# A change to a kernel

A Trainium2 kernel in Tile. Each change is traced through the code before it is run; then its result is given, and at the end why.

## The inputs

From the reference program:

~~~python
D_MODEL = 1024
BATCH = 1
SEQ = 512
DEPTH = 1
GRID_W = 64
CTX_LEN = 256
CONV_WIDTH = D_MODEL // 2
RET_HEADS = 4
RET_HEAD_DIM = (D_MODEL - CONV_WIDTH) // RET_HEADS
RET_WIDTH = RET_HEADS * RET_HEAD_DIM
MIX_WIDTH = CONV_WIDTH + RET_WIDTH
RET_CHUNK = 128
ROPE_BASE = 10000.0
N_EXPERTS = 16
EC_CAPACITY_FACTOR = 2
D_EXPERT = 2 * D_MODEL
RMS_EPS = 1e-6
GN_EPS = 1e-6
SPLITS = (CONV_WIDTH, CONV_WIDTH, CONV_WIDTH, RET_WIDTH, RET_WIDTH, RET_WIDTH, RET_WIDTH)
IN_COLS = sum(SPLITS)
SPLIT_IDX = tuple(int(s) for s in np.cumsum(SPLITS)[:-1])
kernel_name = "hybrid_conv_retention_ec_moe_dit"
_drawn_inputs = setup_inputs
def setup_inputs(seed: int = 0) -> dict:
    key = jax.random.key(seed)
    ks = jax.random.split(key, 22)
    f32 = jnp.float32
    def nrm(k, shape, scale):
        return jax.random.normal(k, shape, f32) * scale
    decay_base = jnp.log(2.0 ** (5.0 + jnp.arange(RET_HEADS, dtype=f32)) - 1.0)
    return {
        "x": nrm(ks[0], (BATCH, SEQ, D_MODEL), 1.0),
        "c": nrm(ks[1], (BATCH, D_MODEL), 1.0),
        "ctx": nrm(ks[2], (BATCH, CTX_LEN, D_MODEL), 1.0),
        "c_ctx": nrm(ks[3], (D_MODEL,), 1.0),
        "w_ada": nrm(ks[4], (DEPTH, D_MODEL, 6 * D_MODEL), 0.5 * D_MODEL ** -0.5),
        "b_ada": nrm(ks[5], (DEPTH, 6 * D_MODEL), 0.02),
        "pre_mix_g": 1.0 + nrm(ks[6], (DEPTH, D_MODEL), 0.05),
        "post_mix_g": 1.0 + nrm(ks[7], (DEPTH, D_MODEL), 0.05),
        "pre_ffn_g": 1.0 + nrm(ks[8], (DEPTH, D_MODEL), 0.05),
        "post_ffn_g": 1.0 + nrm(ks[9], (DEPTH, D_MODEL), 0.05),
        "w_in": nrm(ks[10], (DEPTH, D_MODEL, IN_COLS), D_MODEL ** -0.5),
        "conv_w": nrm(ks[11], (DEPTH, 3, CONV_WIDTH), 3.0 ** -0.5),
        "conv_b": nrm(ks[12], (DEPTH, CONV_WIDTH), 0.02),
        "ret_decay_logit": decay_base[None, None, :] + nrm(ks[13], (DEPTH, 2, RET_HEADS), 0.1),
        "ret_norm_g": 1.0 + nrm(ks[14], (DEPTH, RET_WIDTH), 0.05),
        "w_out": nrm(ks[15], (DEPTH, MIX_WIDTH, D_MODEL), MIX_WIDTH ** -0.5),
        "w_router": nrm(ks[16], (DEPTH, D_MODEL, N_EXPERTS), D_MODEL ** -0.5),
        "b_router": nrm(ks[17], (DEPTH, N_EXPERTS), 0.01),
        "w_gate": nrm(ks[18], (DEPTH, N_EXPERTS, D_MODEL, D_EXPERT), D_MODEL ** -0.5),
        "w_up": nrm(ks[19], (DEPTH, N_EXPERTS, D_MODEL, D_EXPERT), D_MODEL ** -0.5),
        "w_down": nrm(ks[20], (DEPTH, N_EXPERTS, D_EXPERT, D_MODEL), D_EXPERT ** -0.5),
    }
def setup_inputs(seed=0):
    import zlib
    import numpy as np
    out = dict(_drawn_inputs(seed))
    spreads = {}
    factors = {'post_ffn_g': 3.822, 'conv_b': 3.106, 'b_router': 3.761}
    for name, (base, spread) in spreads.items():
        noise = np.random.default_rng([zlib.crc32(name.encode()), seed]).standard_normal(out[name].shape)
        drawn = base * np.exp(spread * noise) if base else spread * noise
        out[name] = __import__('jax').numpy.asarray(drawn.astype(out[name].dtype))
    for name, factor in factors.items():
        out[name] = (out[name] * factor).astype(out[name].dtype)
    return out
~~~

## The kernel

This version passes the check below. Parts that the changes do not touch are left out, as marked.

~~~python
import sys
from collections import deque
from contextlib import ExitStack
import numpy as np
import concourse.bass as bass
import concourse.tile as tile
from concourse import mybir
from concourse._compat import with_exitstack
F32 = mybir.dt.float32
F32R = mybir.dt.float32r
BF16 = mybir.dt.bfloat16
AF = mybir.ActivationFunctionType
# ... lines 13 to 15 left out
D = 1024
N = 512
NB = N // 128
M = 256
MB = M // 128
KC = D // 128
H = 4
HD = 128
E = 16
CAP = 64
F = 2048
GW = 64
SLOTW = 2048
KSCALE = float(HD) ** -0.5
_COLS = {}
_NCOL = 0
# ... lines 32 to 38 left out
class Plan:
    def __init__(self):
        self.on, self.shift, self.ops = True, 0.0, []
        self.writes, self.reads, self.banks, self.masks = {}, {}, set(), {}
        self.code, self.made, self.given = {}, [], 0
        self.free = {"PE": 0.0, "ACT": 0.0, "DVE": 0.0, "POOL": 0.0, "SP": 1.6}
# ... lines 45 to 70 left out
    def note(self, eng, method, real, args, kw, line):
# ... lines 72 to 80 left out
        o.n, o.eng, o.line = len(self.ops), eng, line
# ... lines 82 to 84 left out
        o.after = {}
# ... lines 86 to 113 left out
        self.ops.append(o)
    def cost(self, o, eng, method, outs, ins, args, kw):
        def width(ap):
            n = 1
            for s in ap.shape[1:]:
# ... lines 119 to 122 left out
        if eng == "PE":
# ... lines 124 to 126 left out
            elif kw.get("tile_position") is not None:
                o.us = 0.07
            elif ins[-1].dtype == F32R:
# ... lines 130 to 132 left out
        elif eng == "ACT":
            func = next((a for a in args if isinstance(a, AF)), None)
# ... lines 135 to 138 left out
            if "accum_out" in kw:
                o.us += 0.19
        elif eng == "DVE":
# ... lines 142 to 151 left out
            if "accum_out" in kw:
                o.us += 0.1
        elif eng == "POOL":
            o.us = 0.1 + 0.0025 * n
            o.port = True
        else:
            size = 4 * n * outs[0].shape[0]
            o.us, o.lag = size / 410e3, 2.1
    def order(self):
        ops, free = self.ops[self.given:], self.free
        for o in ops:
            o.next, o.left = [], 0
        ready = {e: [] for e in free}
        for o in ops:
            for q in o.after.values():
                if q.n < self.given:
                    o.ready = max(o.ready, self.lands(q, o))
                else:
                    o.left += 1
                    q.next.append(o)
            if not o.left:
                ready[o.eng].append(o)
        made = []
        while True:
            best = None
            for e, waiting in ready.items():
                for o in waiting:
                    s = max(free[e], o.ready)
# ... lines 180 to 183 left out
                    if best is None or (s, o.rank) < best[0]:
                        best = (s, o.rank), o
            if best is None:
                break
            o = best[1]
            o.at = best[0][0]
            ready[o.eng].remove(o)
            free[o.eng] = o.end = o.at + o.us
            if o.port:
                self.port = o.end
            if o.table is not None:
                self.table = o.table
            made.append(o)
            for q in o.next:
                q.left -= 1
                q.ready = max(q.ready, self.lands(o, q))
                if not q.left:
                    ready[q.eng].append(q)
        assert len(made) == len(ops)
# ... lines 203 to 205 left out
    def lands(q, o):
        return q.end + (q.lag if q.eng != o.eng or q.eng == "SP" else 0.0)
# ... lines 208 to 213 left out
        if line not in self.code:
            self.code[line] = compile("\n" * (line - 1) + "f(*a, **k)", "kernel.py", "exec")
        exec(self.code[line], {"f": getattr(real, method), "a": args, "k": kw})
class _Rank:
    def __init__(self, plan, shift, least):
        self.plan, self.new = plan, (shift, least)
    def __enter__(self):
        self.kept = self.plan.shift, self.plan.least
        self.plan.shift, self.plan.least = self.new
    def __exit__(self, *_):
        self.plan.shift, self.plan.least = self.kept
class _Engine:
    def __init__(self, plan, name, real):
        self.plan, self.name, self.real = plan, name, real
    def __getattr__(self, method):
        plan, real = self.plan, self.real
        def run(*args, **kw):
            if plan.on:
                plan.note(self.name, method, real, args, kw, sys._getframe(1).f_lineno)
            else:
                kw.pop("us", None)
                return plan.give(real, method, args, kw, sys._getframe(1).f_lineno)
# ... lines 236 to 242 stand in the diff
        ("PE", nc.tensor), ("ACT", nc.scalar), ("DVE", nc.vector), ("POOL", nc.gpsimd), ("SP", nc.sync))]
    ctx.enter_context(tc.manual_schedule())
    mm = PE.matmul
    MUL, ADD, SUB = ALU.mult, ALU.add, ALU.subtract
    const_pool = ctx.enter_context(tc.tile_pool(name="const", bufs=1))
    arena = ctx.enter_context(tc.tile_pool(name="arena", bufs=1))
    mix_sb, mix_ps = ExitStack(), ExitStack()
    tmpp = mix_sb.enter_context(tc.tile_pool(name="mixtmp", bufs=1))
    pp = mix_ps.enter_context(tc.tile_pool(name="mixps", bufs=1, space=PSUM))
    def known(t):
        plan.writes[t.tensor.name], plan.reads[t.tensor.name] = [], []
        return t
    class const:
        @staticmethod
        def tile(*a, **k):
            return known(const_pool.tile(*a, **k))
    def view(t, shape, dtype=F32):
        n = 1
        for s in shape[1:]:
            n *= s
        a = t[0:shape[0], 0:n]
        if dtype != F32:
            a = a.bitcast(dtype)
        if len(shape) == 3:
            a = a.rearrange("p (a b) -> p a b", a=shape[1])
        elif len(shape) == 4:
            a = a.rearrange("p (a b c) -> p a b c", a=shape[1], b=shape[2])
        return a
    slots = {}
    def slot(i, shape, dtype=F32):
        return view(slots[i], shape, dtype)
    def anew(*which):
        for i in which:
            slots[i] = known(arena.tile([128, SLOTW], F32, tag=f"slot{i}", name=f"slot{i}"))
    anew(*range(15))
    places = {}
    for tag, width, bufs in (("rope", 1152, 1), ("crow", 1024, 1), ("rtmp", 1024, 1), ("qk", 1024, 1), ("kc", 256, 1),
# ... lines 280 to 283 left out
        places[tag] = [known(tmpp.tile([128, width], F32, tag=f"{tag}{i}", name=tag)) for i in range(bufs)]
    turns = dict.fromkeys(places, 0)
    def tmp(tag, shape, dtype=F32):
        p = places[tag]
        turns[tag] += 1
        return view(p[(turns[tag] - 1) % len(p)], shape, dtype)
# ... lines 290 to 292 left out
    def hbank(shape=(128, 512)):
        turn_w[0] += 1
        return view(banks[(turn_w[0] - 1) % 5], shape)
    def bank(shape=(128, 512), at=None):
        if at is None:
            at = turn_m[0] % 3
            turn_m[0] += 1
        return view(banks[5 + at], shape)
    def load(i, shape, src):
        t = slot(i, shape)
        SP.dma_start(out=t, in_=src)
        return t
    sm = const.tile([128, _NCOL], F32, name="sm")
    rope = view(places["rope"][0], [128, 6, 192])
    crow = places["crow"][0]
# ... lines 308 to 310 left out
    def l_ada(i, at):
        ada[i] = load(at, [128, KC, 256], ada_d[i])
    def l_head(g, h, s):
        whead[g, h] = load(s, [128, 4, 512], wh_d[g, :, 4 * h:4 * h + 4])
    def l_part(h, q, s):
        t = whead[0, h] = slot(s, [128, 4, 512])
        SP.dma_start(out=t[:, 2 * q:2 * q + 2], in_=wh_d[0, :, 4 * h + 2 * q:4 * h + 2 * q + 2])
    def l_conv(g, h, s):
        wconv[g, h] = load(s, [128, 4, 384], wc_d[g, :, 4 * h:4 * h + 4])
    SP.dma_start(out=sm, in_=sm_d)
    for b in range(NB):
        SP.dma_start(out=xs0[b // 2][:, b % 2], in_=x_d[b * 128:(b + 1) * 128])
# ... lines 323 to 325 left out
    for b in range(MB):
        SP.dma_start(out=cxt[:, b], in_=ctx_d[b * 128:(b + 1) * 128])
# ... lines 328 to 331 left out
    def col(name):
        a, b = _COLS[name]
        return sm[:, a:b]
    ident = col("ident")
    wr = col("w_r").rearrange("p (k e) -> p k e", k=KC)
    mhalf = const.tile([128, 8], F32, name="mhalf")
    DVE.memset(mhalf, -0.5)
    warm = mhalf[:, 7:8]
    def rsqrt(out, ms, eps, ms2=None):
        if ms2 is None:
            DVE.tensor_scalar(out, ms, eps, None, op0=ADD)
        else:
            DVE.tensor_scalar(out, ms, ms2, eps, op0=ADD, op1=ADD)
        POOL.tensor_tensor(out, out, mhalf[:, :out.shape[1]], op=ALU.pow, us=0.45 + 0.15 * out.shape[1])
    crep = const.tile([128, KC, 32], F32, name="crep")
    ACT.activation(warm, mhalf[:, 0:1], AF.Silu)
# ... lines 348 to 350 left out
    DVE.tensor_scalar(b1, col("b_ada")[:, 8:16], 1.0, None, op0=ADD)
# ... lines 352 to 354 left out
    def decay_logs():
        lt = tmp("gate", [128, 4, 8])
        DVE.scalar_tensor_tensor(lt[:, 0], col("lam"), -1.0, col("lam"), op0=MUL, op1=ALU.max)
        ACT.activation(lt[:, 1], lt[:, 0], AF.Exp, scale=-1.0)
        DVE.tensor_scalar(lt[:, 2], lt[:, 1], 2.0, None, op0=ADD)
# ... lines 360 to 362 left out
        DVE.tensor_scalar(lt[:, 3], lt[:, 2], 2.0 / 17.0, 2.0 / 15.0, op0=MUL, op1=ADD)
# ... lines 364 to 375 left out
        POOL.iota(rel, [[1, 896]], base=-384, channel_multiplier=-1, allow_small_or_imprecise_dtypes=True, us=0.9)
# ... lines 377 to 391 left out
    idx = const.tile([128, NB, E], F32, name="idx")
# ... lines 393 to 396 left out
        ps = bank()
# ... lines 398 to 421 left out
        ACT.activation(hi, ps, AF.Identity, scale=sc1[:, k, s:s + 1], bias=sh1[:, k, s:s + 1])
# ... lines 423 to 425 left out
        ps = bank()
# ... lines 427 to 430 left out
        ps = bank()
# ... lines 432 to 434 left out
    def split_w(w):
        hi, lo = tmp("whi", [128, w.shape[1]], F32R), tmp("wlo", [128, w.shape[1]], F32R)
# ... lines 437 to 439 left out
    class Head:
# ... lines 441 to 444 left out
        def chunk(self, k):
            hi, lo = split_w(whead[self.g, k // 4][:, k % 4])
            xh, xl = hxh[k // 4][:, k % 4], hxl[k // 4][:, k % 4]
            first, last = k == 0, k == KC - 1
# ... lines 449 to 454 left out
            hi, lo = hi[:, 128:384], lo[:, 128:384]
# ... lines 456 to 460 left out
        def out(self):
            self.qk = qk = tmp("qk", [128, NB, 256])
            self.kc = kc = tmp("kc", [128, MB, 128])
            self.gate = tmp("gate", [128, NB, 128])
            rt = tmp("rtmp", [128, NB, 2, 128])
            self.v = v = [tmp(f"v{s}", [128, 6, 128], F32R) for s in range(2)]
            cos, sin = rope[:, :, 0:64], rope[:, :, 64:192]
            for b in range(NB):
                p = self.ph[b]
                ACT.copy(v[0][:, 2 + b], p[:, 256:384])
                ACT.activation(self.gate[:, b], p[:, 384:512], AF.Silu)
                q4 = p[:, 0:256].rearrange("p (z h e) -> p z h e", z=2, h=2)
                sn = sin[:, 2 + b].rearrange("p (h e) -> p h e", h=2).unsqueeze(1).to_broadcast([128, 2, 2, 64])
                DVE.tensor_tensor(rt[:, b].rearrange("p z (h e) -> p z h e", h=2), q4[:, :, ::-1], sn, MUL)
                DVE.tensor_tensor(qk[:, b].rearrange("p (a e) -> p a e", a=4), p[:, 0:256].rearrange("p (a e) -> p a e", a=4),
                                  cos[:, 2 + b].unsqueeze(1).to_broadcast([128, 4, 64]), MUL)
                DVE.tensor_tensor(v[1][:, 2 + b], p[:, 256:384], v[0][:, 2 + b].bitcast(F32), SUB)
            DVE.tensor_tensor(qk, qk, rt.rearrange("p b z e -> p b (z e)"), ADD)
            pc = self.pc
            ACT.copy(v[0][:, 0:2], pc[:, :, 128:256])
            k4 = pc[:, :, 0:128].rearrange("p b (h e) -> p b h e", h=2)
            o4 = kc.rearrange("p b (h e) -> p b h e", h=2)
            r4 = rt[:, 0:2, 0].rearrange("p b (h e) -> p b h e", h=2)
            DVE.tensor_tensor(r4, k4[:, :, ::-1], sin[:, 0:2].rearrange("p b (h e) -> p b h e", h=2), MUL)
            DVE.tensor_tensor(o4, k4, cos[:, 0:2].unsqueeze(2).to_broadcast([128, 2, 2, 64]), MUL)
            DVE.tensor_tensor(v[1][:, 0:2], pc[:, :, 128:256], v[0][:, 0:2].bitcast(F32), SUB)
            DVE.tensor_tensor(kc, kc, rt[:, 0:2, 0], ADD)
            return self
    mixt = {}
    def retention(hd):
        h, qk, kc, gate, v = hd.g, hd.qk, hd.kc, hd.gate, hd.v
        dl, dc, _ = decays[h]
        qt = [tmp(f"qt{s}", [128, N], F32R) for s in range(2)]
        kt = [tmp(f"kt{s}", [128, 6, 128], F32R) for s in range(2)]
        ps = bank(at=0)
# ... lines 496 to 499 left out
        for at, lo, n, src in ((1, 2, NB, lambda b: qk[:, b, 128:256]), (2, 0, MB, lambda b: kc[:, b])):
# ... lines 501 to 506 left out
        def scores(j, at):
# ... lines 508 to 511 left out
            hi, lo = tmp("shi", [128, N], F32R), tmp("slo", [128, N], F32R)
# ... lines 513 to 517 left out
        def values(j, start, stop):
            hi, lo = sc[j]
# ... lines 520 to 523 left out
        py = bank(at=2)
# ... lines 525 to 531 left out
        ps = bank((128, NB, 128), 0)
# ... lines 533 to 544 left out
        ps = bank(at=1)
# ... lines 546 to 548 left out
        hi, lo = mixt["r"][0][:, h], mixt["r"][1][:, h]
        ACT.mul(hi, ps, g)
        DVE.scalar_tensor_tensor(lo, ps, g, hi.bitcast(F32), op0=MUL, op1=SUB)
    def conv(g):
        ps = [hbank() for _ in range(3)]
        for k in range(KC):
            hi, lo = split_w(wconv[g, k // 4][:, k % 4])
# ... lines 556 to 565 left out
        ACT.activation(y, u, AF.Identity, scale=cw[:, 4 + g:5 + g], bias=col("conv_b")[:, g:g + 1])
# ... lines 567 to 570 left out
        hi, lo = mixt["c"][0][:, g], mixt["c"][1][:, g]
# ... lines 572 to 575 left out
    for _ in range(6):
        mm(banks[4], zero[:, 0:128], zero, start=True, stop=True)
    with plan.rank(1e6):
        for _ in range(16):
# ... lines 580 to 610 left out
    ring = deque((7, 6, 8))
    def weights(g, f):
        for h in range(2):
            f(g, h, ring[0])
            ring.rotate(-1)
# ... lines 616 to 618 left out
    anew(11, 12, 13, 14)
    mixt = {"c": (slot(11, [128, H, N], F32R), slot(12, [128, H, N], F32R)),
            "r": (slot(13, [128, H, N], F32R), slot(14, [128, H, N], F32R))}
    for g in range(H):
        with plan.rank(-1e5):
            hd.out()
        if g == H - 1:
            ACT.activation(warm, hd.gate[:, NB - 1, 0:1], AF.Exp, scale=0.0)
# ... lines 627 to 647 left out
    for j, i in enumerate((9, 10, ring[0], ring[1])):
        wo_raw.append(slot(i, [128, 2, D]))
        for s in range(2):
            SP.dma_start(out=wo_raw[j][:, s], in_=wo_d[128 * wo_rows[2 * j + s]:128 * wo_rows[2 * j + s] + 128])
    def wo_split(j, eng):
        wo.append([slot(i, [128, 2, D], F32R) for i in wo_at[j]])
        for s in range(2):
            t, hi, lo = wo_raw[j][:, s], wo[j][0][:, s], wo[j][1][:, s]
            ACT.copy(hi, t)
            eng.tensor_tensor(lo, t, hi.bitcast(F32), SUB)
    for j in range(3):
        wo_split(j, DVE if j else POOL)
    def wo_mm(dst, b, i, hf):
        row = wo_rows[i]
        src = mixt["c"] if row < 4 else mixt["r"]
        s = slice(128 * b, 128 * b + 128)
        ah, al = src[0][:, row % 4, s], src[1][:, row % 4, s]
        c = slice(512 * hf, 512 * hf + 512)
        wh, wl = wo[i // 2][0][:, i % 2, c], wo[i // 2][1][:, i % 2, c]
        mm(dst, ah, wh, start=(i == 0), stop=False)
        mm(dst, ah, wl, start=False, stop=False)
        mm(dst, al, wh, start=False, stop=(i == 7))
# ... lines 670 to 672 left out
    rb = const.tile([128, E], F32, name="rb")
# ... lines 674 to 676 left out
    DVE.tensor_tensor(m, m, col("b_ada")[:, 16:48], ADD)
    DVE.tensor_tensor(v1, mods[:, 0], col("post_mix"), MUL)
    DVE.tensor_tensor(v2, mods[:, 3], col("post_ffn"), MUL)
    DVE.scalar_tensor_tensor(s2, mods[:, 2], 1.0, col("pre_ffn"), op0=ADD, op1=MUL)
    ps = bank()
    for k in range(KC):
        mm(ps[:, 0:E], sh2[:, k:k + 1].to_broadcast([128, 128]), wr[:, k], start=(k == 0), stop=(k == KC - 1))
    DVE.tensor_tensor(rb, ps[:, 0:E], col("b_r"), ADD)
    for hf in range(2):
        ps = bank()
        for k in range(4):
            PE.transpose(ps[:, 128 * k:128 * k + 128], v1[:, 4 * hf + k:4 * hf + k + 1].to_broadcast([128, 128]), ident)
        ACT.copy(vbc[:, 512 * hf:512 * hf + 512], ps)
    po = [hbank() for _ in range(4)]
    for i in range(6):
        for b, hf in ((1, 1), (0, 0), (0, 1), (1, 0)):
            wo_mm(po[2 * b + hf], b, i, hf)
    plan.flush()
    anew(9, 10)
    free = deque()
    pending = deque()
    held = set()
    moe_slots = {}
    class Piece:
        def __init__(self, shape, srcs):
            self.shape, self.srcs, self.t, self.i = shape, srcs, None, None
        def load(self):
            self.i = i = free.popleft()
            if i in moe_slots:
                self.t = moe_slots[i](self.shape)
            else:
                anew(i)
                self.t = slot(i, self.shape)
            for sel, src in self.srcs:
                SP.dma_start(out=self.t if sel is None else self.t[:, sel], in_=src)
        def done(self):
            if self.i not in held:
                free.append(self.i)
                pump()
    def pump():
        while pending and free:
            pending.popleft().load()
    def queue(shape, srcs):
        p = Piece(shape, srcs)
        pending.append(p)
        return p
    wgate, wup, wdown = [], [], []
    for e in range(E):
        wgate.append([queue([128, F], [(None, wg_d[e, 128 * k:128 * k + 128])]) for k in range(8)])
        wup.append([queue([128, F], [(None, wu_d[e, 128 * k:128 * k + 128])]) for k in range(8)])
        if e < E - 1:
            if e == 0:
                late = pending.pop()
            wdown.append([queue([128, 2, D], [(None, wd_d[e, 256 * k:256 * k + 256].rearrange("(c p) d -> p c d", c=2))])
                          for k in range(8)])
# ... lines 732 to 741 stand in the diff
    for b in range(NB):
        SP.dma_start(out=xp[:, b], in_=x_d[128 * b:128 * b + 128])
    for i in ("a0", "a1", "zx", "b0", "b1", "hh"):
        moe_slots[i] = lambda shape, i=i: moe.tile(shape, F32, tag=i, name=i)
    held.update(("a0", "a1", "zx", "hh"))
    pm = {0: po[0:2], 1: po[2:4]}
    spare = hbank()
    tcount = [0]
    def tbank(shape=(128, 512)):
        tcount[0] += 1
        return view(po[(tcount[0] - 1) % 4], shape)
    hh = known(moe.tile([128, 2, D], F32, tag="hh", name="hh"))
    p_eq = known(moe.tile([128, 512], F32, tag="eq", name="p_eq"))
    p_pg = known(moe.tile([128, 1024], F32, tag="pg", name="p_pg"))
    p_pt = known(moe.tile([128, 1024], F32, tag="pt", name="p_pt"))
    p_xs = known(moe.tile([128, 1024], F32, tag="xs", name="p_xs"))
    lps = [known(moe.tile([128, 128], F32, tag=f"lp{i}", name="lp")) for i in range(2)]
    p_lo = known(moe.tile([128, 64], F32, tag="lo", name="p_lo"))
    los, sts, la = [p_lo[:, 16 * i:16 * i + 16] for i in range(2)], [p_lo[:, 32 + 4 * i:36 + 4 * i] for i in range(2)], p_lo[:, 48:64]
    ms = const.tile([128, NB, 4], F32, name="ms")
    rs1 = const.tile([128, NB], F32, name="rs1")
    rs2 = const.tile([128, NB], F32, name="rs2")
    aff = const.tile([128, NB, E], F32, name="aff")
    idy = const.tile([128, NB, E], F32, name="idy")
    hs = [slice(0, 512), slice(512, 1024)]
    wr2 = view(p_pg, [128, KC, 32])
    POOL.memset(wr2, 0.0)
    DVE.tensor_tensor(wr2[:, :, 0:E], wr, s2.unsqueeze(2).to_broadcast([128, KC, E]), MUL)
# ... lines 770 to 772 left out
    rel = view(p_xs, [128, 128])
    POOL.iota(rel, [[1, 128]], base=0, channel_multiplier=-1, allow_small_or_imprecise_dtypes=True, us=0.4)
    DVE.tensor_scalar(tri, rel, 0.0, None, op0=ALU.is_ge)
    def square(src, out):
        ACT.activation(p_eq, src, AF.Square, scale=1.0 / 32.0, accum_out=out)
    def post_half(b, hf):
        p = pm[b][hf]
        square(p, ms[:, b, hf:hf + 1])
        DVE.tensor_tensor(hh[:, 0, hs[hf]], p, vbc[:, hs[hf]], MUL)
    def post_sum(b):
        for hf in range(2):
            x = xp[:, b, hs[hf]]
            DVE.scalar_tensor_tensor(x, hh[:, 0, hs[hf]], rs1[:, b:b + 1], x, op0=MUL, op1=ADD)
            square(x, ms[:, b, 2 + hf:3 + hf])
        rsqrt(rs2[:, b:b + 1], ms[:, b, 2:3], 1e-6, ms[:, b, 3:4])
    def turned(src, xt, eng, alloc=tbank):
        for hf in range(2):
            ps = alloc((128, 4, 128))
            for k in range(4):
                kk = 4 * hf + k
                PE.transpose(ps[:, k], src[:, 128 * kk:128 * kk + 128], ident)
            if eng[hf] is ACT:
                ACT.copy(xt[:, 4 * hf:4 * hf + 4], ps)
# ... lines 796 to 799 left out
    def logits(xt, alloc=tbank):
        ps = alloc()
        for r in range(2):
            for g in range(4):
                k = 4 * r + g
                mm(ps[32 * g:32 * g + 32, 0:128], wr2[:, k], xt[:, k], start=(r == 0), stop=(r == 1),
                   tile_position=(0, 32 * g), skip_group_check=True)
        lp = lps[lcount[0] % 2]
        lcount[0] += 1
        ACT.copy(lp, ps[:, 0:128])
        o = ps[:, 128:128 + E]
        mm(o, lp, col("sel"), start=True, stop=True, skip_group_check=True)
        return o
    def softmax(b, o):
        lo, st = los[b % 2], sts[b % 2]
        DVE.scalar_tensor_tensor(lo, o, rs2[:, b:b + 1], rb, op0=MUL, op1=ADD)
        DVE.tensor_reduce(st[:, 0:1], lo, axis=AX.X, op=ALU.max, negate=True)
        ACT.activation(lo, lo, AF.Exp, bias=st[:, 0:1], accum_out=st[:, 1:2])
        DVE.reciprocal(st[:, 2:3], st[:, 1:2])
        DVE.tensor_scalar(aff[:, b], lo, st[:, 2:3], None, op0=MUL)
    ex = p_pt[0:E]
    first, work, cand, lastv = ex[:, 0:256], ex[:, 256:512], ex[:, 512:704], ex[:, 704:832]
    best, blast, low = ex[:, 832:896], ex[:, 896:960], ex[:, 960:961]
    def to_rows(b, dst, alloc=tbank):
        ps = alloc()
        PE.transpose(ps[0:E, 0:128], aff[:, b], ident)
        ACT.copy(dst, ps[0:E, 0:128])
    def fall(dst, src, n):
        cur = src
# ... lines 829 to 834 left out
    def route(b, alloc=tbank):
        o = logits(turned(xp[:, b], hh[:, 1].rearrange("p (k c) -> p k c", k=KC), (ACT, ACT), alloc), alloc)
        softmax(b, o)
    def post(b):
        for hf in range(2):
            post_half(b, hf)
        rsqrt(rs1[:, b:b + 1], ms[:, b, 0:1], 1e-6, ms[:, b, 1:2])
# ... lines 842 to 844 left out
        for b, hf in ((0, 0), (0, 1), (1, 0), (1, 1)):
# ... lines 846 to 848 left out
    for b in range(2):
        route(b)
        to_rows(b, first[:, 128 * b:128 * b + 128])
# ... lines 852 to 860 left out
    fall(cand[:, 0:64], first, 256)
    fall(best, cand, 192)
    for i in range(2, 8):
        for hf in range(2):
            wo_mm(pm[3][hf], 3, i, hf)
    with plan.rank(-1e5):
        for h in range(2):
            DVE.tensor_tensor(hh[:, 0, hs[h]], pm[3][h], vbc[:, hs[h]], MUL)
            square(pm[3][1 - h], ms[:, 3, 1 - h:2 - h])
        rsqrt(rs1[:, 3:4], ms[:, 3, 0:1], 1e-6, ms[:, 3, 1:2])
        xa = turned(xp[:, 3], view(p_xs, [128, KC, 128]), (ACT, ACT), bank)
# ... lines 872 to 876 left out
        DVE.scalar_tensor_tensor(la, ob, rs1[:, 3:4], la, op0=MUL, op1=ADD)
        softmax(3, la)
        ACT.activation(warm, sts[1][:, 2:3], AF.Silu, scale=0.0)
# ... lines 880 to 883 left out
        ps = tbank()
        tb = ps[:, 0:E]
        PE.transpose(tb, low.to_broadcast([E, 128]), ident[0:E, 0:E])
        tb = tb.unsqueeze(1).to_broadcast([128, NB, E])
        DVE.tensor_tensor(ge[:, 0], aff, tb, op=ALU.is_gt)
        DVE.tensor_tensor(ge[:, 1], aff, tb, op=ALU.is_equal)
        g2 = ge.rearrange("p s b e -> p (s b) e")
        ps = tbank()
        cum = ps[:, 0:128]
        mm(cum, tri, ge.rearrange("p s b e -> p (s b e)"), start=True, stop=False, skip_group_check=True, us=0.1)
        for f in range(7):
            n = 7 - f
            mm(cum[:, 16 * (f + 1):], ones, g2[:, f:f + 1].to_broadcast([128, n, E]), start=False, stop=(f == 6),
               skip_group_check=True, us=0.1)
        c3 = cum.rearrange("p (s b e) -> p s b e", s=2, b=NB)
        DVE.tensor_tensor(idx, c3[:, 0], ge[:, 0], MUL)
        DVE.tensor_tensor(idy, c3[:, 1], ge[:, 1], MUL)
        DVE.tensor_tensor(idx, idx, idy, ADD)
    v2b = vbc
    for hf in range(2):
        ps = tbank()
        for k in range(4):
            PE.transpose(ps[:, 128 * k:128 * k + 128], v2[:, 4 * hf + k:4 * hf + k + 1].to_broadcast([128, 128]), ident)
        ACT.copy(v2b[:, 512 * hf:512 * hf + 512], ps)
    with plan.rank(1e6):
        ps = spare
        for _ in range(40):
            mm(ps[:, 0:128], ident, xp[:, 3, 0:128], start=True, stop=True)
        for _ in range(2):
            mm(ps[:, 0:128], low.to_broadcast([E, 128]), lastv, start=True, stop=True)
        for _ in range(6):
            mm(ps[:, 0:64], ident, idx.rearrange("p b e -> p (b e)"), start=True, stop=True)
    iota = col("slot")
    LAST = E // 2 - 1
    zx, hht = [], []
    mbank = tbank
    def z_and_xs():
        t = moe.tile([128, 2, 1024], F32, tag="zx", name="zx")
        zx.extend((t[:, 0].rearrange("p (a c) -> p a c", a=2), t[:, 1].rearrange("p (a c) -> p a c", a=KC)))
    class Pair:
        def __init__(self, p):
            self.p = p
            self.pr = None
            e = 2 * p
            if p:
                self.eq = moe.tile([128, NB, 2, CAP], F32, tag="eq", name="eq")
                self.pg = moe.tile([128, NB, 4, CAP], F32, tag="pg", name="pg")
            else:
                self.eq, self.pg = view(p_eq, [128, NB, 2, CAP]), view(p_pg, [128, NB, 4, CAP])
            for b, o in [(b, o) for b in range(NB) for o in range(2)]:
                c = e + o
                DVE.tensor_scalar(self.eq[:, b, o], iota, idx[:, b, c:c + 1], rs2[:, b:b + 1], op0=ALU.is_equal, op1=MUL)
            order = ((0, 0), (1, 1), (2, 0)) if p < LAST else ((0, 0), (1, 0), (2, 1), (3, 1))
# ... lines 937 to 944 stand in the diff
                self.xs = zx[1]
            elif p:
                self.xs = moe.tile([128, KC, 128], F32, tag="xs", name="xs")
            else:
                self.xs = view(p_xs, [128, KC, 128])
        def rows(self, b, hfs=(0, 1)):
            if not self.pr:
                self.pr = [mbank(), mbank()]
            for hf in hfs:
                mm(self.pr[hf], self.eq[:, b].rearrange("p a c -> p (a c)"), xp[:, b, hs[hf]],
                   start=(b == 0), stop=(b == NB - 1))
        def rows_out(self):
            self.xr = hht[0] if hht else view(p_pt, [128, 2, 512])
            ACT.copy(self.xr[:, 0], self.pr[0])
            DVE.tensor_copy(self.xr[:, 1], self.pr[1])
        def turn(self, hf):
            ps = mbank()
            for j in range(4):
                PE.transpose(ps[:, 128 * j:128 * j + 128], self.xr[:, hf, 128 * j:128 * j + 128], ident)
            for j in range(4):
                k = 4 * hf + j
                o, i = self.xs[:, k], ps[:, 128 * j:128 * j + 128]
                if k % 2:
                    ACT.activation(o, i, AF.Identity, scale=s2[:, k:k + 1], bias=sh2[:, k:k + 1])
                else:
                    DVE.tensor_scalar(o, i, s2[:, k:k + 1], sh2[:, k:k + 1], op0=MUL, op1=ADD)
        def step(self, k):
            if k < NB:
                self.rows(k)
            elif k == 4:
                self.rows_out()
            elif k < 7:
# ... lines 977 to 983 stand in the diff
                    PE.transpose(ps[:, 128 * b:128 * b + 128], self.pg[:, b, a:a + 2].rearrange("p a c -> p (a c)"), ident)
                ACT.copy(self.pt[:, o], ps)
    pr = Pair(0)
    for hf in range(2):
        for b in range(NB):
            pr.rows(b, (hf,))
    pr.rows_out()
    pr.turn(0)
    plan.flush()
    plan.on = False
    free.extend([ring[0], ring[1], ring[2], "b0", "b1", "a0", "a1", "zx", 4, 5, 0, 2, 1, 3, 9, 10, "hh", 11, 12, 13, 14])
# ... lines 995 to 1002 stand in the diff
        DVE.tensor_tensor(a, a, ps, ADD)
    def combine(pr, z):
        if pr.p == 0:
            acc.extend(moe.tile([128, 2, D], F32, tag=f"a{i}", name="acc") for i in range(2))
        for b in range(NB):
            for hf in range(2):
                ps = mbank()
                mm(ps, pr.pt[:, hf, 128 * b:128 * b + 128], z[:, hf], start=True, stop=True)
                if pr.p == 0:
                    DVE.tensor_copy(acc[b // 2][:, b % 2, hs[hf]], ps)
                else:
                    add(b, hf, ps)
    def single(pr, z):
        for b in range(NB):
            for hf in range(2):
                ps = mbank()
# ... lines 1019 to 1025 stand in the diff
        order = [(m, k) for m in range(2) for k in range(8)]
        if e == 0:
            order = [q for q in order if ws[q[0]][q[1]].i not in held] + [q for q in order if ws[q[0]][q[1]].i in held]
        left = [[k for m, k in order if m == 0], [k for m, k in order if m == 1]]
        for m, k in order:
            w = ws[m][k]
            for i in range(2):
                for hf in range(2):
                    mm(gu[m][i][64 * hf:64 * hf + 64], pr.xs[:, k, 64 * odd:64 * odd + 64],
                       w.t[:, 512 * (2 * i + hf):512 * (2 * i + hf) + 512], start=(k == left[m][0]), stop=(k == left[m][-1]),
                       tile_position=(0, 64 * hf), skip_group_check=True)
# ... lines 1037 to 1042 stand in the diff
        hv, ht = hht
        for i in range(2):
            ACT.activation(hv[:, i], gu[0][i], AF.Silu)
            DVE.tensor_tensor(hv[:, i], hv[:, i], gu[1][i], MUL)
        if not odd:
            pr.back()
        for i in range(2):
            ps = mbank()
            for j in range(4):
                PE.transpose(ps[:, 128 * j:128 * j + 128], hv[:, i, 128 * j:128 * j + 128], ident)
            if i:
                ACT.copy(ht[:, 4:8].rearrange("p a c -> p (a c)"), ps)
            else:
                DVE.tensor_copy(ht[:, 0:4].rearrange("p a c -> p (a c)"), ps)
        def lhs(fc):
            nb, j = fc // 4, fc % 4
            return ht[:, (nb // 2) * 4 + j, 64 * (nb % 2):64 * (nb % 2) + 64]
        return lhs
    def down(e, lhs, z, swap):
        ps = mbank()
        for k in range(8):
            for c in range(2):
                fc = 2 * k + c
                for hf in range(2):
                    dh = hf ^ swap
                    mm(ps[64 * hf:64 * hf + 64], lhs(fc), wdown[e][k].t[:, c, 512 * dh:512 * dh + 512],
# ... lines 1069 to 1086 stand in the diff
        for odd in range(2):
# ... lines 1088 to 1094 stand in the diff
            if p < LAST:
                ps = down(e, lhs, z, odd)
                DVE.tensor_copy(z[0:64, odd], ps[0:64])
                ACT.copy(z[64:128, 1 - odd], ps[64:128])
            elif not odd:
                ps = down(e, lhs, z, 0)
                ACT.copy(z[:, 0], ps)
                single(pr, z)
# ... lines 1103 to 1152 stand in the diff
    def cols(v, n):
        return np.asarray(v, f).reshape(n, 128).T
    def rep(v):
        return np.broadcast_to(np.asarray(v, f).reshape(1, -1), (128, np.asarray(v).size))
    w_r = np.asarray(a["w_router"], f)[0].reshape(KC, 128, E).transpose(1, 0, 2).reshape(128, KC * E)
    sm = np.concatenate([
        cols(a["c"], 8), cols(a["c_ctx"], 8), cols(a["b_ada"], 48), cols(a["pre_mix_g"], 8), cols(a["post_mix_g"], 8),
        cols(a["pre_ffn_g"], 8), cols(a["post_ffn_g"], 8), cols(a["conv_w"], 12), cols(a["conv_b"], 4),
        cols(a["ret_norm_g"], 4), rep(a["ret_decay_logit"]), rep(a["b_router"]), w_r, np.eye(128, dtype=f),
        rep(np.arange(1, CAP + 1, dtype=f)), np.tile(np.eye(32, E, dtype=f), (4, 1))], axis=1)
    half = HD // 2
    inv = (f(1.0) / np.power(10000.0, np.arange(half) / half).astype(f)).astype(f)
    ang = np.arange(M + N, dtype=f)[:, None] * inv[None, :]
    cos, sin = np.cos(ang), np.sin(ang)
    rope = np.concatenate([cos, -sin, sin], 1).reshape(6, 128, 192).transpose(1, 0, 2)
    wa = np.asarray(a["w_ada"], f)[0]
    sec = [wa[:, 1024 * i:1024 * i + 1024] for i in range(6)]
    pieces = [np.concatenate([s[:, 128 * i:128 * i + 128] for s in sec[:2]], 1) for i in range(KC)]
    w_ada = np.stack([p.reshape(KC, 128, 256).transpose(1, 0, 2) for p in pieces])
    w_adat = wa[:, 2048:].T.reshape(8, 4, 128, D).transpose(0, 2, 1, 3)
    wi = np.asarray(a["w_in"], f)[0]
    cb, cc, cx, q, k, v, g = [wi[:, 512 * i:512 * i + 512] for i in range(7)]
    def group(parts, i):
        w = np.concatenate([t[:, 128 * i:128 * i + 128] for t in parts], 1)
# ... lines 1177 to 1185 stand in the diff
    import concourse.tile as _tile
    from concourse import mybir as _mybir
    from concourse.bass_utils import run_bass_kernel_spmd as _run
    nc = _bacc.Bacc("TRN2", target_bir_lowering=False, num_devices=1)
    laid = _layout({k: _np.asarray(v) for k, v in inputs.items()})
    arrays, args = {}, []
    for name in _INS:
        a = _np.ascontiguousarray(laid[name])
        arrays[f"in_{name}_dram"] = a
        args.append(nc.dram_tensor(f"in_{name}_dram", a.shape, _mybir.dt.from_np(a.dtype), kind="ExternalInput").ap())
    for i, (shape, dtype) in enumerate(_OUTS):
        dt = _mybir.dt.from_np(_np.dtype(dtype))
        args.append(nc.dram_tensor(f"out_{i}_dram", shape, dt, kind="ExternalOutput").ap())
    args[-1] = args[-1].rearrange("o n d -> (o n) d")
    with _tile.TileContext(nc) as tc:
        block_kernel(tc, *args)
# ... lines 1202 to 1204 left out
~~~

## The check

Each version is built for the chip and then run in the instruction-level simulator with its race detector on. The run must end, and the outputs must be finite and agree with the reference within bounds. A version can fail by a data race, a semaphore race, a deadlock, NaN or inf, wrong values, a read of memory that it has not written, or a refusal by the build. The simulator fills memory that was never written with NaN and refuses most reads of bytes that still belong to an earlier tile. Tile gives a tile its slot at its first write; tiles of one tag take their slots in the order in which the code first writes them, while other ready work may be reordered; a deadlock over slots is found when the kernel is built. The race detector takes semaphore waits and drains, with what follows from them, as order. Queue order serves between TensorE's matmuls and transposes, except in the row-tile case below; on another engine it does not order a compute instruction's write after an earlier compute instruction's read, whatever the distance. It also counts as data races, when nothing orders them, two engines on one PSUM bank and 32-partition quadrant, reads included; two matmuls from different row tiles of one tiling mode into one bank and quadrant; and two Pool instructions in which different Q7 cores both read or both write the same 16 partitions, the cores being counted from each operand's start partition. A wait on an engine's compute instruction covers its earlier compute instructions. Most reads of SBUF or PSUM bytes last written under another tensor's name are refused, padding included.

## Change 1, to the kernel above

~~~diff
--- before.py
+++ after.py
@@ -236,7 +236,7 @@
         return run
 @with_exitstack
 def block_kernel(ctx: ExitStack, tc: tile.TileContext, sm_d, crow_d, rope_d, x_d, ctx_d, ada_d, adat_d, wh_d, wc_d, wo_d,
-                 wg_d, wu_d, wd_d, out_d):
+                 wg_d, wu_d, wd_d, wl_d, out_d):
     nc = tc.nc
     plan = Plan()
     PE, ACT, DVE, POOL, SP = [plan.engine(n, e) for n, e in (
@@ -732,10 +732,10 @@
             if e == 0:
                 pending.insert(len(pending) - 7, late)
         else:
-            def src(r, n, k):
-                return wd_d[e, r:r + 128 * n, 512 * (k // 4):512 * (k // 4) + 512].rearrange("(c p) d -> p c d", c=n)
-            wdown.append([queue([128, 4, 512], [(None, src(512 * (k % 4), 4, k))]) for k in range(7)])
-            wdown[e].append(queue([128, 4, 512], [(slice(c, c + 1), src(1536 + 128 * c, 1, 7)) for c in range(4)]))
+            wdown.append([queue([128, 4, 512], [(None, wl_d[k].rearrange("p (c d) -> p c d", c=4))]) for k in range(4)])
+            q4 = [wl_d[k].rearrange("p (c d) -> p c d", c=8) for k in range(4, 8)]
+            wdown[e].extend(queue([128, 8, 256], [(None, t)]) for t in q4[:3])
+            wdown[e].append(queue([128, 8, 256], [(slice(c, c + 2), q4[3][:, c:c + 2]) for c in range(0, 8, 2)]))
     mix_sb.close()
     moe = ctx.enter_context(tc.tile_pool(name="moe", bufs=1, reuse_waits="tile"))
     xp = known(moe.tile([128, NB, D], F32, name="xp"))
@@ -937,8 +937,11 @@
             for b in range(NB):
                 for at, o in order:
                     c = e + o
-                    POOL.tensor_scalar(self.pg[:, b, at], iota, idx[:, b, c:c + 1], aff[:, b, c:c + 1],
-                                       op0=ALU.is_equal, op1=MUL)
+                    if p == LAST and o:
+                        POOL.tensor_scalar(self.pg[:, b, at], iota, idx[:, b, c:c + 1], None, op0=ALU.is_equal)
+                    else:
+                        POOL.tensor_scalar(self.pg[:, b, at], iota, idx[:, b, c:c + 1], aff[:, b, c:c + 1],
+                                           op0=ALU.is_equal, op1=MUL)
             if p % 2:
                 if not zx:
                     z_and_xs()
@@ -977,7 +980,7 @@
                 self.turn(k - 5)
         def back(self):
             self.pt = moe.tile([128, 2, N], F32, tag="pt", name="pt")
-            for o in range(2):
+            for o in range(2 if self.p < LAST else 1):
                 ps = mbank()
                 a = 2 * o if self.p == LAST else o
                 for b in range(NB):
@@ -995,8 +998,12 @@
     pump()
     mix_ps.close()
     mp = ctx.enter_context(tc.tile_pool(name="moeps", bufs=1, space=PSUM, reuse_waits="tile"))
+    in_turn = deque(range(8))
+    def bank_at(i, shape=(128, 512)):
+        return mp.tile(list(shape), F32, tag=f"b{i}", name="b")
     def mbank(shape=(128, 512)):
-        return mp.tile(list(shape), F32, tag="b", name="b", bufs=8)
+        in_turn.rotate(-1)
+        return bank_at(in_turn[-1], shape)
     acc = []
     def add(b, hf, ps):
         a = acc[b // 2][:, b % 2, hs[hf]]
@@ -1019,7 +1026,7 @@
                 q = slice(64 * hf, 64 * hf + 64)
                 mm(ps, pr.pt[q, 0, 128 * b:128 * b + 128], z[q, 0], start=True, stop=True, tile_position=(64 * hf, 0))
                 add(b, hf, ps)
-    def expert(e, pr, nxt):
+    def expert(e, pr, nxt, hook=None):
         odd = e % 2
         ws = (wgate[e], wup[e])
         gu = [[mbank(), mbank()] for _ in ws]
@@ -1037,6 +1044,8 @@
             w.done()
             if nxt is not None and m:
                 nxt.step(k)
+            if hook is not None:
+                hook(m, k)
         if not hht:
             t = moe.tile([128, 2, 1024], F32, tag="hh", name="hh")
             hht.extend((t[:, 0].rearrange("p (a c) -> p a c", a=2), t[:, 1].rearrange("p (a c) -> p a c", a=8)))
@@ -1069,18 +1078,43 @@
                        start=(fc == 0), stop=(fc == 15), tile_position=(0, 64 * hf), skip_group_check=True)
             wdown[e][k].done()
         return ps
-    def down_last(e, lhs, dh, between):
+    def down_last(e, lhs, pieces, cols, between):
         ps = mbank()
-        for k in range(4):
-            for c in range(4):
-                fc = 4 * k + c
-                hf = c % 2
-                mm(ps[64 * hf:64 * hf + 64], lhs(fc), wdown[e][4 * dh + k].t[:, c],
+        fc = 0
+        for k in pieces:
+            for c in range(SLOTW // cols):
+                hf = fc % 2
+                mm(ps[64 * hf:64 * hf + 64, 0:cols], lhs(fc), wdown[e][k].t[:, c],
                    start=(fc < 2), stop=(fc >= 14), tile_position=(0, 64 * hf), skip_group_check=True)
-                if (k, c) in between:
-                    next(between[k, c])
-            wdown[e][4 * dh + k].done()
+                fc += 1
+                if fc in between:
+                    between[fc]()
+            wdown[e][k].done()
         return ps
+    rooms, pq = [], []
+    def room():
+        i = next(i for i in free if not isinstance(i, str))
+        free.remove(i)
+        anew(i)
+        return view(slots[i], [128, SLOTW], F32R)
+    def before_last(m, k):
+        if (m, k) == (0, 3):
+            pq.extend(in_turn.popleft() for _ in range(NB))
+            ps = bank_at(pq[2])
+            for b in range(NB):
+                mm(ps[:, 0:1], pr.pg[:, b, 2:4].rearrange("p a c -> p (a c)"), aff[:, b, E - 1:E], start=(b == 0), stop=(b == NB - 1))
+            DVE.tensor_copy(rs2[:, 0:1], ps[:, 0:1])
+        elif (m, k) == (0, 7):
+            assert not pending
+            rooms.append(room())
+            ps = bank_at(pq[3])
+            for b in range(NB):
+                PE.transpose(ps[:, 128 * b:128 * b + 128], pr.pg[:, b, 2:4].rearrange("p a c -> p (a c)"), ident)
+            ACT.copy(rooms[0][:, 0:512], ps)
+        b = {(0, 4): 0, (0, 5): 1, (1, 0): 2, (1, 2): 3}.get((m, k))
+        if b is not None:
+            pq[b] = bank_at(pq[b])
+            mm(pq[b], ident, acc[b // 2][:, b % 2, hs[1]], start=True, stop=False, skip_group_check=True)
     pr.turn(1)
     nxt = None
     for p in range(E // 2):
@@ -1088,7 +1122,7 @@
             e = 2 * p + odd
             if odd and p < LAST:
                 nxt = Pair(p + 1)
-            lhs = expert(e, pr, nxt if odd and p < LAST else None)
+            lhs = expert(e, pr, nxt if odd and p < LAST else None, before_last if e == E - 1 else None)
             if not zx:
                 z_and_xs()
             z = zx[0]
@@ -1103,50 +1137,69 @@
         if p < LAST:
             combine(pr, z)
             pr = nxt
-    def last_back(ps, b, first):
-        mm(ps, pr.pt[:, 1, 128 * b:128 * b + 128], z, start=first, stop=True, skip_group_check=True)
-    pq = [mbank() for _ in range(NB)]
-    def sums():
+    rooms.append(room())
+    one = rooms[0][:, 0:512]
+    gl = rs2[:, 0:1]
+    def scaled(ps, n, r, at):
+        hi, lo = rooms[r][:, at:at + n], rooms[r][:, at + n:at + 2 * n]
+        ACT.mul(hi, ps[:, 0:n], gl)
+        DVE.scalar_tensor_tensor(lo, ps[:, 0:n], gl, hi.bitcast(F32), op0=MUL, op1=SUB)
+        return hi, lo
+    def back(ps, b, zs, first):
+        s = slice(128 * b, 128 * b + 128)
+        for i, zp in enumerate(zs):
+            mm(ps, one[:, s], zp, start=(first and i == 0), stop=(i == 1), skip_group_check=True)
+    def rows_of(b, h):
+        return acc[b // 2][:, b % 2, hs[h]]
+    def square_of(a, out):
+        sq = moe.tile([128, 512], F32, tag="eq", name="sq")
+        ACT.activation(sq[:, 0:a.shape[1]], a, AF.Square, scale=1.0 / 32.0, accum_out=out)
+    bk = []
+    def half(b):
+        ps = mbank()
+        back(ps, b, za, True)
+        add(b, 0, ps)
+        square_of(rows_of(b, 0), ms[:, b, 0:1])
+        POOL.tensor_tensor(rows_of(b, 0), rows_of(b, 0), v2b[:, hs[0]], MUL)
+    def third(b):
+        p = pq[b][:, 0:256]
+        back(p, b, zb, False)
+        square_of(p, ms[:, b, 1:2])
+        DVE.tensor_tensor(p, p, v2b[:, 512:768], MUL)
+        DVE.tensor_scalar(ms[:, b, 3:4], ms[:, b, 0:1], ms[:, b, 1:2], 1e-6, op0=ADD, op1=ADD)
+    def spread(f, at):
+        return {n: (lambda b=b: f(b)) for b, n in enumerate(at)}
+    za = scaled(down_last(E - 1, lhs, range(4), 512, {}), 512, 0, 512)
+    zb = scaled(down_last(E - 1, lhs, range(4, 6), 256, spread(half, (4, 7, 10, 13))), 256, 1, 0)
+    zc = scaled(down_last(E - 1, lhs, range(6, 8), 256, spread(third, (4, 6, 8, 10))), 256, 1, 512)
+    for i in range(2):
         for b in range(NB):
-            mm(pq[b], ident, acc[b // 2][:, b % 2, hs[1]], start=True, stop=False, skip_group_check=True)
-            yield
-    def first_half():
-        bk = [mbank(), mbank()]
-        for b in range(NB):
-            last_back(bk[b % 2], b, True)
-            add(b, 0, bk[b % 2])
-            a = acc[b // 2][:, b % 2, hs[0]]
-            sq = moe.tile([128, 512], F32, tag="eq", name="sq")
-            ACT.activation(sq, a, AF.Square, scale=1.0 / 32.0, accum_out=ms[:, b, 0:1])
-            POOL.tensor_tensor(a, a, v2b[:, hs[0]], MUL)
-            yield
-    sm_it = sums()
-    ps = down_last(E - 1, lhs, 0, {(k, 3): sm_it for k in range(4)})
-    z = zx[0][:, 0]
-    ACT.copy(z, ps)
-    fh = first_half()
-    ps = down_last(E - 1, lhs, 1, {(0, 3): fh, (1, 1): fh, (1, 3): fh, (2, 1): fh})
-    z = zx[0][:, 1]
-    DVE.tensor_copy(z, ps)
-    def finish(b):
-        for h in (1, 0):
-            a, x = acc[b // 2][:, b % 2, hs[h]], xp[:, b, hs[h]]
-            if h or b in (0, NB - 1):
-                DVE.scalar_tensor_tensor(a, a, rs1[:, b:b + 1], x, op0=MUL, op1=ADD)
-            else:
-                ACT.mul(a, a, rs1[:, b:b + 1])
-                POOL.tensor_tensor(a, a, x, ADD)
-            SP.dma_start(out=out_d[128 * b:128 * b + 128, hs[h]], in_=a)
+            mm(pq[b][:, 256:512], one[:, 128 * b:128 * b + 128], zc[i], start=False, stop=(i == 1), skip_group_check=True)
+    def gated(b):
+        p = pq[b][:, 256:512]
+        DVE.tensor_tensor(p, p, v2b[:, 768:1024], MUL)
+    def out(b, h, eng):
+        a, x, r = rows_of(b, h), xp[:, b, hs[h]], rs1[:, b:b + 1]
+        if eng is DVE:
+            DVE.scalar_tensor_tensor(a, pq[b] if h else a, r, x, op0=MUL, op1=ADD)
+        else:
+            ACT.mul(a, a, r)
+            POOL.tensor_tensor(a, a, x, ADD)
+        SP.dma_start(out=out_d[128 * b:128 * b + 128, hs[h]], in_=a)
     for b in range(NB):
-        last_back(pq[b], b, False)
-        sq = moe.tile([128, 512], F32, tag="eq", name="sq")
-        ACT.activation(sq, pq[b], AF.Square, scale=1.0 / 32.0, accum_out=ms[:, b, 1:2])
-        DVE.tensor_tensor(acc[b // 2][:, b % 2, hs[1]], pq[b], v2b[:, hs[1]], MUL)
-        rsqrt(rs1[:, b:b + 1], ms[:, b, 0:1], 1e-6, ms[:, b, 1:2])
+        square_of(pq[b][:, 256:512], ms[:, b, 2:3])
+        ACT.activation(rs1[:, b:b + 1], ms[:, b, 2:3], AF.Identity, bias=ms[:, b, 3:4])
+        POOL.tensor_tensor(rs1[:, b:b + 1], rs1[:, b:b + 1], mhalf[:, 0:1], op=ALU.pow)
+        gated(b)
         if b:
-            finish(b - 1)
-    finish(NB - 1)
-_INS = ["sm", "crow", "rope", "x", "ctx", "w_ada", "w_adat", "w_head", "w_conv", "w_out", "w_gate", "w_up", "w_down"]
+            out(b - 1, 1, DVE)
+        if b == 2:
+            out(0, 0, ACT)
+    out(1, 0, ACT)
+    out(2, 0, DVE)
+    out(3, 1, DVE)
+    out(3, 0, DVE)
+_INS = ["sm", "crow", "rope", "x", "ctx", "w_ada", "w_adat", "w_head", "w_conv", "w_out", "w_gate", "w_up", "w_down", "w_last"]
 _OUTS = [((1, N, D), "float32")]
 def _layout(a):
     f = np.float32
@@ -1177,9 +1230,14 @@
         return w.reshape(KC, 128, w.shape[1]).transpose(1, 0, 2)
     w_head = np.stack([group((q, k, v, g), i) for i in range(4)])
     w_conv = np.stack([group((cc, cx, cb), i) for i in range(4)])
+    wd = np.asarray(a["w_down"], f)[0]
+    wl = [wd[E - 1, 512 * i:512 * i + 512, 0:512].reshape(4, 128, 512) for i in range(4)]
+    wl += [wd[E - 1, 1024 * i:1024 * i + 1024, c:c + 256].reshape(8, 128, 256) for c in (512, 768) for i in range(2)]
+    w_last = np.stack([t.transpose(1, 0, 2).reshape(128, 2048) for t in wl])
     return {
         "sm": sm, "crow": rep(a["c"]), "rope": rope, "x": a["x"][0], "ctx": a["ctx"][0], "w_ada": w_ada, "w_adat": w_adat, "w_head": w_head, "w_conv": w_conv,
-        "w_out": a["w_out"][0], "w_gate": a["w_gate"][0], "w_up": a["w_up"][0], "w_down": a["w_down"][0]}
+        "w_out": a["w_out"][0], "w_gate": a["w_gate"][0], "w_up": a["w_up"][0], "w_down": wd[:E - 1],
+        "w_last": w_last}
 def kernel(**inputs):
     import numpy as _np
     import concourse.bacc as _bacc
~~~

### Trace

1. Diff in order.
 - `wl_d` joins the signature, and `w_last` joins `_INS`.
 - The last expert's down pieces become four `[128,4,512]` and four `[128,8,256]`.
 - For `p == LAST`, `o == 1`, `pg` becomes a plain 0/1 match.
 - `back` makes only `o=0` for the last pair.
 - PSUM tags change from one tag `b` with `bufs=8` to `b0`..`b7`, taken from the deque `in_turn`.
 - `expert` gets a hook.
 - `down_last` takes pieces, a width and a dict of callbacks.
 - `room` takes arena slots. `before_last` takes banks, writes `rs2[:, 0:1]` and fills `rooms[0]`.
 - The tail is rewritten: `scaled`, `back`, `half`, `third`, `gated`, `out`.
 - `_layout` builds `w_last` and cuts `w_down` to 15 experts.

2. Argument order and layout. `_INS` ends `w_gate, w_up, w_down, w_last`, and the signature ends `wg_d, wu_d, wd_d, wl_d, out_d`, so they match. `wl[0..3]` are rows 512i, columns 0:512, as 4 blocks of 128 rows. `wl[4],wl[5]` are columns 512:768, rows 0 and 1024, as 8 blocks. `wl[6],wl[7]` are columns 768:1024. Each flattens to [128, 2048]. For e = 15 only `wl_d` is read, so the cut of `w_down` leaves no index of 15. Closed.

3. `down_last` arithmetic. With 512 columns, `SLOTW // cols` is 4 and four pieces give fc 0..15. With 256 it is 8 and two pieces give 0..15. `start=(fc < 2)` clears partitions 0:64 at fc=0 and 64:128 at fc=1, which are separate quadrants. The last writes are fc=14 and 15. Row blocks match `lhs(fc)`. The sums are sound.

4. Gate value. For LAST, `order` is (0,0),(1,0),(2,1),(3,1), so `pg[:, b, 2:4]` holds the expert-15 match twice, over 128 columns. Four matmuls against `aff[:, b, E-1:E]` sum over tokens and leave the affinity of each slot on both partition halves. `rs2` was last needed for `eq` in `Pair(7)`, built during e=13 on DVE, the same engine that overwrites it; Tile tracks that dependence. `z` scaled by `gl` through the 0/1 matrix equals the earlier product. Closed.

5. Does `room()` find a numbered slot at (0,7)? The 21 initial slots hold pieces 0..20. Four are held (a0, a1, zx, hh), leaving a cycle of 17 in the order r0, r1, r2, b0, b1, 4, 5, 0, 2, 1, 3, 9, 10, 11, 12, 13, 14. Piece n ≥ 21 sits at (n-21) mod 17. Gate piece 7 of expert 15 is n = 367, and 346 mod 17 = 6, which is slot 5. The last piece, n = 383, took position 362 mod 17 = 5, freed by gate piece 6, so `assert not pending` holds and slot 5 is free. The later `room()` sees the up slots 0, 2, 1, 3, ... and takes 0. Both are numbers.

6. Room columns. `rooms[0]`: `one` at 0:512, `za` hi at 512:1024, lo at 1024:1536. `rooms[1]`: `zb` at 0:256 and 256:512, `zc` at 512:768 and 768:1024. There is no overlap, and each part is written before it is read.

7. Bank rotation in expert 15. Call the four `gu` banks A, B, C, D. After them `in_turn` is [o1,o2,o3,o4,A,B,C,D]. At (0,3) `in_turn.popleft()` runs NB = 4 times, so the deque becomes [A,B,C,D] and `pq` holds o1..o4. Nothing returns them. The hook uses `pq[2]` at (0,3) and retakes it at (1,0); it uses `pq[3]` at (0,7) and retakes it at (1,2). Each first tile's reader (DVE for `gl`, ACT for `one`) needs only earlier PE work, so those two hand-overs can progress.

8. Continue the rotation, now four long. The two transposes at the end of `expert` take A and B, and `in_turn` is [C,D,A,B]. First `down_last`: `ps = mbank()` takes C; `scaled` reads it. Second `down_last`: `ps = mbank()` takes D, with `spread(half, (4, 7, 10, 13))` as callbacks. Each `half` has its own `ps = mbank()`:
 - count 4, `half(0)`: A
 - count 7, `half(1)`: B
 - count 10, `half(2)`: C, whose earlier reader is the already issued `scaled` for `za`
 - count 13, `half(3)`: D

9. Is D still in use at count 13? `fc += 1` precedes the test, so count 13 comes after the matmul of fc=12. The matmuls of fc=13, 14 and 15 still write the outer `ps` in D, and `scaled(..., 256, 1, 0)` reads it after `down_last` returns. `bank_at` makes a new tile of the same tag with `bufs=1`, so `back(ps, 3, za, True)` makes its first write on a slot whose old tile has three writes and two reads to come.

10. Can the scheduler order around this? The kernel is under `tc.manual_schedule()`, and `plan.on` is False here, so instructions are issued in written order. The new tile's first matmul on PE waits for the outer tile's release. That release waits for the ACT and DVE reads in `scaled`. Those need PE matmuls fc=13..15, which stand behind the waiting matmul on the same PE queue. The Trainium skill's TensorE page says matmuls start and complete in program order, only weight loads being pulled ahead. The cycle is closed.

11. Does a line give `half` another bank? `bk = []` is set and never used in the printed lines; `half` calls `mbank()` every time. The deque is altered only by `rotate` and `popleft`. No line breaks the cycle.

12. Remaining places. In the third `down_last`, `third` takes no bank. In `third`, one PSUM tensor input and one SBUF input are legal for DVE. `gated` and the squares touch `pq` banks under tile dependences, and GpSimd touches only SBUF. `out` for `h=1` reads all of `pq[b]`, where 0:256 was gated in `third` and 256:512 in `gated`.

13. Weighing. Layout, slots and arithmetic hold. The one fault is that four rotating banks serve six requests from the first `down_last` through `half(3)`, so the sixth falls on the still-open accumulator. It does not depend on timing, and it should show as a slot deadlock when the kernel is built, before any value is computed.

Verdict before the run: it deadlocks (chance of passing: 4 in 100).

### Result

The version deadlocked.

~~~text
DeadlockException: Deadlock detected!
Tile b_6110 (needed by I-6111, InstMatmult from kernel.py::1151) is waiting for a slot of tag 'b0' of pool 'moeps' (bufs=1); all of that tag's slots are held by b_6075.
If the tiles on a line above must be live at the same time, raise bufs= for their tag or give some of them another tag.
  line 1258, in kernel: with _tile.TileContext(nc) as tc:
~~~

## Trying a fix

Steps 8 to 10 found it. Tile `b_6110` is the bank that `half(3)` requests, I-6111 its first `back` matmul; `b_6075`, holding `b0`, is the accumulator of the second `down_last`. A repair must keep the callbacks off it; the unused `bk` offers two shared banks.

~~~diff
--- before.py
+++ after.py
@@ -1157,5 +1157,7 @@
     bk = []
     def half(b):
-        ps = mbank()
+        if b < 2:
+            bk.append(mbank())
+        ps = bk[b % 2]
         back(ps, b, za, True)
         add(b, 0, ps)
~~~

`half(0)` and `half(1)` take A and B, and the later two write those same tiles again after `add` has read them. D stays with the open accumulator, and the third `down_last` gets C, whose readers were issued long before. New overwrites within a tile are tracked dependences on earlier work, so no new cycle. The remaining risk is a data race or wrong value in the rewritten tail, which the build failure kept from running. Chance of passing: 88 in 100.

The patched version passed the check.

The pass confirms that no slot cycle is left and that the rewritten tail, which the failed build kept from running, has no race or wrong value in the simulator; the patched version was not run on a chip. The patch cures the fault. It gives up no part of the change: `half(2)` and `half(3)` wait for the `add` of `half(0)` and `half(1)`, the depth of two that `bk` had before.

## Why change 1 failed

A tag with one slot admits a new tile only after the last access to the old one. The message shows the slot still held, and Tile's release of a tile depends on all of that tile's accesses. That the matmuls of fc 13 to 15 stay behind the waiting one is inferred from `tc.manual_schedule()` and `plan.on = False`; the deadlock agrees with it.

Before the change, `pq` kept four of the eight slots, the two `down_last` calls took one each, and `first_half` took two once and reused them, so no callback asked for an open accumulator's slot.

On a chip. The build stops while the instructions are being ordered, so no program exists and nothing reaches a chip.

The trace in hindsight. Steps 8 to 10 decided it, and they hold: six requests from the first `down_last` through `half(3)` fall on four tags, and at count 13 the matmuls of fc 13, 14 and 15 are still to come. Step 5's arithmetic also holds: 346 mod 17 = 6 is slot 5, and 362 mod 17 = 5 is slot 4, freed by gate piece 6. The build bears out the cycle of step 10. The failing version's values in steps 3 to 6 and 12 were never computed; the patched version keeps those lines apart from the banks of `half`, and passes.

To carry over. When callbacks that take tiles are nested inside an open accumulation, list every tile they first write before the accumulator's last reader, and who holds its slot. Such a write deadlocks if no slot of its tag is free and the accesses that would release one must come after the write, as later matmuls on the same queue do under `tc.manual_schedule()`.
